# A change to a kernel

A Trainium2 kernel in Tile. Each change is traced through the code before it is run; then its result is given, and at the end why.

## The inputs

From the reference program:

~~~python
D_MODEL = 1024
BATCH = 1
SEQ = 1024
DEPTH = 1
D_FF = 2816
HEAD_DIM = 64
NSA_HEADS = 8
NSA_KV_GROUPS = 2
NSA_HPG = NSA_HEADS // NSA_KV_GROUPS
CMP_BLOCK = 32
CMP_STRIDE = 16
CMP_HIDDEN = 256
SEL_BLOCK = 64
SEL_TOP_N = 16
SEL_Q_BLOCK = 64
WINDOW = 512
WIN_Q_BLOCK = 128
FOX_HEADS = 8
FOX_Q_BLOCK = 128
MEM_LEN = 256
MEM_HEADS = 4
MEM_HEAD_DIM = D_MODEL // MEM_HEADS
NUM_BUCKETS = 32
MAX_DISTANCE = 128
RMS_EPS = 1e-6
NEG_INF = -1e30
FORCE_BONUS = 1e4
NSA_Q = NSA_HEADS * HEAD_DIM
NSA_KV = NSA_KV_GROUPS * HEAD_DIM
FOX_W = FOX_HEADS * HEAD_DIM
IN_SPLITS = (NSA_Q, NSA_KV, NSA_KV, NSA_KV, NSA_KV, NSA_KV, NSA_KV, 3 * NSA_HEADS,
             FOX_W, FOX_W, FOX_W, FOX_HEADS, D_MODEL, D_MODEL)
IN_WIDTH = NSA_Q + 6 * NSA_KV + 3 * NSA_HEADS + 3 * FOX_W + FOX_HEADS + 2 * D_MODEL
kernel_name = 'hybrid_nsa_fox_macaron'
~~~

The reference program's inputs, by name, type and shape:

~~~text
x: float32 [1, 1024, 1024]
mem: float32 [1, 256, 1024]
rel_bias_table: float32 [32, 8]
ffn1_norm: float32 [1, 1024]
ffn1_w_gate: float32 [1, 1024, 2816]
ffn1_w_up: float32 [1, 1024, 2816]
ffn1_w_down: float32 [1, 2816, 1024]
mix_norm: float32 [1, 1024]
mix_w_in: float32 [1, 1024, 4896]
mix_b_forget: float32 [1, 8]
cmp_pos_k: float32 [1, 32, 64]
cmp_pos_v: float32 [1, 32, 64]
cmp_k_w1: float32 [1, 2048, 256]
cmp_k_w2: float32 [1, 256, 64]
cmp_v_w1: float32 [1, 2048, 256]
cmp_v_w2: float32 [1, 256, 64]
w_up_nsa: float32 [1, 512, 1024]
w_up_fox: float32 [1, 512, 1024]
mix_w_out: float32 [1, 1024, 1024]
mem_q_norm: float32 [1, 1024]
mem_kv_norm: float32 [1, 1024]
mem_w_q: float32 [1, 1024, 1024]
mem_w_kv: float32 [1, 1024, 2048]
mem_w_o: float32 [1, 1024, 1024]
ffn2_norm: float32 [1, 1024]
ffn2_w_gate: float32 [1, 1024, 2816]
ffn2_w_up: float32 [1, 1024, 2816]
ffn2_w_down: float32 [1, 2816, 1024]
final_norm: float32 [1024]
~~~

## The kernel

This version passes the check below. Parts that the changes do not touch are left out, as marked.

~~~python
import math
from contextlib import ExitStack
import numpy as np
import concourse.bass as bass
import concourse.tile as tile
from concourse import mybir
from concourse.masks import make_identity
F32 = mybir.dt.float32
F32R = mybir.dt.float32r
BF16 = mybir.dt.bfloat16
AF = mybir.ActivationFunctionType
ALU = mybir.AluOpType
# ... lines 13 to 15 left out
P = 128
S = 1024
D = 1024
NT = S // P
KC = D // P
# ... lines 21 to 37 left out
    def col(key, w, c0, n=P):
# ... lines 39 to 56 left out
    for j, (k0, k1) in enumerate(((0, 3), (3, 6), (6, 8))):
# ... lines 58 to 94 left out
def _arrays(inputs):
# ... lines 96 to 109 left out
    return {k: np.ascontiguousarray(v) for k, v in arrays.items()}, index
# ... lines 111 to 120 stand in the diff
        self.on, self.run, self.after, self.uses = on, run, after, uses
        self.rank, self.delay, self.table = rank, delay, table
        self.heirs, self.missing = [], len(after)
        self.engine = self.start = self.end = None
        for a in after:
            a.heirs.append(self)
        for u in uses:
            u.users += 1
class Plan:
# ... lines 130 to 137 stand in the diff
        acc = [(x, False) for x in reads] + [(x, True) for x in writes]
        acc = [(x if isinstance(x, tuple) else (x, None), w) for x, w in acc]
        for (b, key), w in acc:
            for k, o, ww in b.log:
# ... lines 142 to 147 left out
                uses[id(b)] = b
# ... lines 149 to 155 stand in the diff
    @staticmethod
    def lag(a, b):
        if a == b:
            return {"DVE": 128.0, "ACT": 142.0}.get(a, 0.0)
        return 200.0 if a == "PE" else 235.0 if b == "PE" else 75.0 if a == "POOL" else 170.0 if b == "POOL" else 135.0
# ... lines 161 to 173 stand in the diff
        free = dict.fromkeys(("PE", "ACT", "DVE", "POOL", "SP"), 0.0)
        table = None
        ready = [o for o in self.ops if not o.missing]
        by_rank, low, done = sorted(self.ops, key=lambda o: o.rank), 0, []
        while len(done) < len(self.ops):
# ... lines 179 to 196 left out
            if o.table and o.table != table:
                table, cost = o.table, cost + 1300.0
            o.start, o.engine, o.end = t, e, t + cost + o.delay
            free[e] = t + cost
# ... lines 201 to 214 stand in the diff
            for h in o.heirs:
                h.missing -= 1
                if not h.missing:
                    ready.append(h)
        self.total = max(o.end for o in done)
# ... lines 220 to 241 stand in the diff
        return [self.t[hf][s][k // 2]()[:, (k % 2) * 512 + a:(k % 2) * 512 + b] for s in range(2)]
class Forms:
    SUMS = {1: ((0, 0), (1, 1), 1), 2: ((0, 0),), 3: ((0, 1), (1, 1), -1), 4: ((1, 0), (0, 0), -1), 5: ((1, 1),),
# ... lines 245 to 251 stand in the diff
        return [self.t[i][s][k // 2]()[:, (k % 2) * 512:(k % 2) * 512 + 512] for s in range(2)]
class Block:
    def __init__(self, ctx, tc, io, index):
# ... lines 255 to 271 left out
        self.pools = {n: pool(n, k, **({"space": PSUM} if n == "ps" else {})) for n, k in POOLS.items()}
        self.plan = Plan(POOLS, TAGS)
        self.r, self.rate = 0.0, 1.0
        self.turn = Buf(None, None)
# ... lines 276 to 288 stand in the diff
    def act(self, n, run, reads, writes, count=1, sbuf=False, acc=False, table=None, rank=None, hold=()):
        ns = 0.833 * n + 53 * count + sbuf * 40 + 93 * acc
        self.plan.op({"ACT": ns}, lambda _: run(), reads, writes, self.r if rank is None else rank, table=table,
                     hold=hold)
    def dve(self, ns, run, reads, writes, rank=None, delay=0.0):
        self.plan.op({"DVE": ns}, lambda _: run(), reads, writes, self.r if rank is None else rank, delay)
    def pool(self, ns, run, reads, writes, rank=None):
        self.plan.op({"POOL": ns}, lambda _: run(), reads, writes, self.r if rank is None else rank)
    def dma(self, nbytes, run, reads, writes, rank=None):
        self.plan.op({"SP": max(60.0, nbytes / 350.0)}, lambda _: run(), reads, writes,
                     self.r if rank is None else rank, 2000.0)
    def mm3(self, out, a, b, first, last, more=False):
        mm = self.nc.tensor.matmul
        mm(out, a[0], b[0], start=first, stop=False, skip_group_check=more)
        mm(out, a[0], b[1], start=False, stop=False, skip_group_check=more)
        mm(out, a[1], b[0], start=False, stop=last, skip_group_check=more)
# ... lines 305 to 307 left out
    def split(self, n, src, hi, lo, reads, wh, wl, scale=None, count=1, rank=None, sbuf=False):
        nc = self.nc
        def f():
            for s, h in zip(src(), hi()):
                if scale is None:
                    nc.scalar.copy(h, s)
                else:
                    nc.scalar.activation(h, s, AF.Copy, scale=scale)
        def g():
            for s, h, l in zip(src(), hi(), lo()):
                if scale is None:
                    nc.vector.tensor_sub(l, s, h.bitcast(F32))
                else:
                    nc.vector.scalar_tensor_tensor(l, s, scale, h.bitcast(F32), op0=ALU.mult, op1=ALU.subtract)
        self.act(n, f, reads, wh, count=count, rank=rank, sbuf=sbuf, hold=[b[0] if isinstance(b, tuple) else b for b in wl])
        self.dve(1.04 * n + 70 * count, g, list(reads) + list(wh), wl, rank=rank)
    def weight(self, key, lead=14.0):
        nc = self.nc
        raw, hi, lo = self.buf("wr"), self.buf("w", F32R), self.buf("w", F32R)
# ... lines 327 to 331 left out
    def gain(self, name, lead=20.0):
# ... lines 333 to 341 left out
        key = lambda j: j if parts > 1 else None
# ... lines 343 to 370 left out
        hf, off = t // 4, (t % 4) * P
        put = lambda s, k: H.t[hf][s][k // 2]().rearrange("p (k t) -> p k t", k=2)[:, :, off:off + P]
        self.norm_T(x, g, put, lambda s, j: H.t[hf][s][2 * j:2 * j + 2], t % 4)
    def proj(self, key, hT, evac, lead=14.0):
        w = self.weight(key, lead)
        for hf in range(2):
            ps = self.buf("mm")
# ... lines 378 to 384 stand in the diff
    def sum_on(self, n, out, a, b, sign, reads, writes, rank=None):
        nc = self.nc
        op = ALU.add if sign > 0 else ALU.subtract
        self.dve(1.04 * n + 70, lambda: nc.vector.tensor_tensor(out(), a(), b(), op=op), reads, writes, rank)
    def left_sums(self, key0, key1, lead=12.0):
        nc = self.nc
        raw = [self.buf("wa") for _ in range(2)]
        for b, key in zip(raw, (key0, key1)):
# ... lines 393 to 396 left out
        def make(i):
            parts, rank = self.LEFT[i], self.r - lead
            w, src = self.buf("wf", F32R), [raw[ij[0]] for ij in parts[:2]]
            if len(parts) == 1:
                val, rd = lambda: quarter(parts[0]), src
            else:
                t = self.buf("ws")
                self.sum_on(512, t, lambda: quarter(parts[0]), lambda: quarter(parts[1]), parts[2], src, [t], rank)
                val, rd = t, [t]
            self.act(512, lambda: nc.scalar.copy(w()[:, 0:512], val()), rd, [(w, 0)], sbuf=True, rank=rank + 3)
            self.dve(603, lambda: nc.vector.tensor_sub(w()[:, 512:1024], val(), w()[:, 0:512].bitcast(F32)),
                     rd + [(w, 0)], [(w, 1)], rank=rank + 3)
            return w
        return make
    def seven(self, key0, key1, F, use, apart=False):
        nc = self.nc
        make = self.left_sums(key0, None if apart else key1)
        x, y, z = (self.buf("z") for _ in range(3))
        vt = self.buf("vt")
        v, d = lambda: vt()[:, 0:512], lambda: vt()[:, 512:1024]
        def product(i, bank, first):
            w = make(i)
            for k in range(4):
# ... lines 420 to 439 stand in the diff
        use(1, 1, d, [(vt, 1)])
        product(7, z, False)
        self.dve(603, lambda: sub(v, z), [z], [(vt, 0)])
        use(0, 0, v, [(vt, 0)])
    def norm_forms(self, x, g, F, t):
        nc, off, half = self.nc, (t % 4) * P, t // 4
        xn = self.buf("xn")
        self.rms(x, g, xn, slack=1000.0)
        raw = F.raw[t] = self.buf("R" if half else "xs")
        for j in range(2):
# ... lines 450 to 453 left out
            self.pe(436, tr, [xn], [ps])
# ... lines 455 to 460 stand in the diff
            src = [(F.raw[4 * ij[1] + t % 4], ij[0]) for ij in parts[:2]]
# ... lines 462 to 467 left out
            put = lambda s, i=i: [F.t[i][s][a]().rearrange("p (k t) -> p k t", k=2)[:, :, off:off + P] for a in range(2)]
# ... lines 469 to 474 stand in the diff
        def parts(c):
            sg = [self.buf("sg") for _ in range(2)]
            at = lambda i, j, sg=sg: sg[i]()[:, j * 512:j * 512 + 512]
            def gate(i, j, view, reads, sg=sg, at=at):
                self.act(512, lambda: nc.scalar.activation(at(i, j), view(), AF.Silu), reads, [(sg[i], j)], table="silu")
# ... lines 480 to 483 left out
            for i, parts in self.LEFT.items():
# ... lines 485 to 493 left out
                self.dma(262144, lambda i=i, c=c, val=val: nc.sync.dma_start(gd[i]()[c], val()), rd, [(gd[i], c)])
# ... lines 495 to 503 stand in the diff
                s = early[c][j] if c < AHEAD else next(rows[c])
                for _ in s:
                    pass
            next(rows[c])
        return gd
    def ffn_down(self, n, gd, x, done):
        nc, H = self.nc, NFF // 2
        R = {i: v for i, v in Forms.SUMS.items()}
# ... lines 512 to 516 left out
        def load(i, k, m, lead=10.0):
# ... lines 518 to 534 left out
            for b, tag in ((raw, "gf"), (src[0], "df")):
# ... lines 536 to 540 left out
                made.append(hl)
            return made
        def stage(i, bank, first, evac):
            def one(k, q, t, g, w):
# ... lines 545 to 551 stand in the diff
                if k < H - 3:
# ... lines 553 to 582 left out
    def memory_kv(self, lead):
# ... lines 584 to 586 left out
        mT = [[self.buf("mT", F32R) for _ in range(2)] for _ in range(2)]
# ... lines 588 to 596 left out
        at = lambda k, a, b: [mT[s][k // 4]()[:, (k % 4) * 256 + a:(k % 4) * 256 + b] for s in range(2)]
        def keys(c):
            w, ps, kt = self.weight(("mk", c)), self.buf("mm"), self.buf("cc", F32R)
            for j in range(2):
# ... lines 601 to 607 stand in the diff
        def values(ch):
            mT = [[self.buf("mT", F32R) for _ in range(2)] for _ in range(2)]
            for s, j in ((s, j) for j in range(2) for s in range(2)):
                self.dma(524288, lambda s=s, j=j: nc.sync.dma_start(mT[s][j]().bitcast(F32), md[s][j]()), [md[s][j]], [mT[s][j]],
# ... lines 612 to 614 left out
            for j in range(4):
                w = self.weight(("mv", ch, j))
                for t in range(2):
                    def run(j=j, t=t, w=w):
                        for q in range(2):
# ... lines 620 to 626 stand in the diff
                for s in range(2):
                    self.dma(262144, lambda s=s, t=t, vt=vt: nc.sync.dma_start(self.vd[ch][t]()[:, s, :], vt[s]().bitcast(F32)),
                             [vt[s]], [(self.vd[ch][t], s)])
        return [lambda c=c: keys(c) for c in range(8)] + [lambda ch=ch: values(ch) for ch in range(2)]
    def compress(self, hT):
# ... lines 632 to 636 left out
        blocks = []
        self.compressed = kcc, vcs
        for which in "kv":
            kc = [self.buf("kc") for _ in range(2)]
            def clear(kc=kc):
# ... lines 642 to 661 stand in the diff
            pos, w2r = self.buf("cs"), self.buf("cs")
            w2 = self.buf("cs", F32R)
            self.dma(8192, lambda wi=wi, pos=pos: nc.sync.dma_start(pos()[:, 0:16], io["pos"][wi]), [], [pos], self.r - 20)
# ... lines 665 to 683 left out
            for j in range(4):
                w1 = self.weight(("c" + which, j))
                def run(j=j, w1=w1, fl=fl, ph=ph):
                    for q in range(4):
# ... lines 688 to 694 stand in the diff
            def cube(v=v, u=u):
                nc.vector.tensor_mul(u(), v(), v())
                nc.vector.tensor_scalar(u(), u(), 0.044715, 1.0, op0=ALU.mult, op1=ALU.add)
# ... lines 698 to 715 left out
                def run(po=po, wv=wv, hv=hv):
                    for q in range(2):
                        self.mm3(po()[0:64, 0:P], wv(q), hv(q, 0, P), q == 0, q == 1)
# ... lines 719 to 727 left out
                    def run(g=g, po=po, wv=wv, hv=hv):
                        for q in range(2):
                            self.mm3(po()[0:64, 0:64], hv(q, 64 * g, 64 * g + 64), wv(q), q == 0, q == 1)
# ... lines 731 to 742 left out
        ps = self.buf("mm")
# ... lines 744 to 750 left out
    def small_columns(self, hT, V):
        nc = self.nc
        self.gate = self.keep([P, NT, 24], "gate")
        area = self.buf("area")
        gf = lambda: area()[:, 0:NT * 32].rearrange("p (t n) -> p t n", n=32)
        ws = [self.weight(("sv", j)) for j in range(3)]
        for t in range(NT):
            ps = self.buf("mm")
            off = (t % 4) * P
            for j, (k0, k1) in enumerate(((0, 3), (3, 6), (6, 8))):
                def run(t=t, k0=k0, k1=k1, off=off, ps=ps):
# ... lines 762 to 768 stand in the diff
                       [ps], vb, vb, count=4)
            self.act(32, lambda t=t, ps=ps: nc.scalar.copy(gf()[:, t, :], ps()[:, 2 * P:VW]), [ps], [(area, t)])
        gate = self.gate
# ... lines 772 to 808 left out
        ps, pt = self.buf("mm"), self.buf("mm")
        flat = lambda t: t.rearrange("p h b -> p (h b)")
# ... lines 811 to 819 left out
    def proj_q(self, key, hT, Q, hi_at, **k):
        def evac(hf, ps):
            sl = slice(hf * 512, hf * 512 + 512)
            for e in range(2):
                h0 = hi_at[e]
                self.split(512, lambda e=e: [ps()[64 * e:64 * e + 64, :]], lambda e=e, h0=h0: [Q[e]()[h0:h0 + 64, sl]],
                           lambda e=e, h0=h0: [Q[e]()[64 - h0:128 - h0, sl]], [ps], [(Q[e], hf)], [(Q[e], hf)], scale=-0.125)
        self.proj(key, hT, evac, **k)
# ... lines 828 to 849 left out
        def evac(hf, ps):
            vt, pt = self.buf("t"), self.buf("mm")
            self.act(512, lambda: nc.scalar.copy(vt(), ps()), [ps], [vt])
            def tr():
                for q in range(4):
                    self.tr(pt()[:, q * P:(q + 1) * P], vt()[:, q * P:(q + 1) * P])
            self.pe(436, tr, [vt], [pt])
            for e in range(2):
                v = lambda s, e=e: [V[e]()[:, hf * 512:hf * 512 + 512].rearrange("p (t n) -> p t n", n=P)[:, :, 64 * s:64 * s + 64]]
                self.split(256, lambda e=e: [pt().rearrange("p (q h d) -> p q h d", h=2, d=64)[:, :, e, :]],
                           lambda v=v: v(0), lambda v=v: v(1), [pt], [(V[e], hf)], [(V[e], hf)])
# ... lines 861 to 864 left out
        def evac(hf, ps):
            t = self.buf("t")
            self.act(512, lambda: nc.scalar.activation(t(), ps(), AF.Tanh, scale=0.5), [ps], [t], table="exp")
            self.dma(262144, lambda: nc.sync.dma_start(self.gd[name][c]()[:, hf * 512:hf * 512 + 512], t()),
                     [t], [(self.gd[name][c], hf)])
        self.proj(key, hT, evac, **k)
    def group(self, kind, i, nb, r, Q, K1, K2, V, bias, out, unit, last=True, k0=0, mask=None, cmp=None, gate=None):
        nc = self.nc
        mm = nc.tensor.matmul
        rank = self.r
        pe = lambda ns, run, reads, writes: self.plan.op({"PE": ns}, lambda _: run(), reads, writes, rank)
        keys = lambda bs, b: [(x, h) for x in bs for h in range((b + 3) // 4)]
        p, m, l = [self.buf("p") for _ in range(2)], [self.buf("sm") for _ in range(2)], self.buf("sm")
        total = 0.0
        row = [nb[e] * P for e in range(2)]
        z = lambda e: p[e]()[:, 896:960]
        for e in range(2):
# ... lines 882 to 887 left out
            for j, (b, w) in enumerate(pieces):
                end = j == len(pieces) - 1
                st = self.buf("s")
                def scores(e=e, b=b, w=w, end=end, st=st):
                    q = Q[e]()[:, i[e] * P:(i[e] + 1) * P]
                    c = max(2, w) * P
                    ks = slice((k0 + b) * P, (k0 + b) * P + c)
                    mm(st()[:, 0:c], q, K1()[:, ks], start=True, stop=False)
# ... lines 896 to 902 stand in the diff
                    def masked(w=w, st=st):
# ... lines 904 to 917 left out
            def exps(e=e, j=len(pieces) - 1):
                nc.scalar.activation(p[e]()[:, 0:row[e]], p[e]()[:, 0:row[e]], AF.Exp, bias=m[e]()[:, j:j + 1], scale=-1.0,
                                     accum_out=l()[:, e:e + 1])
                if cmp:
                    nc.scalar.activation(z(e), z(e), AF.Exp, bias=m[e]()[:, 2:3], scale=-1.0, accum_out=l()[:, 2 + e:3 + e])
# ... lines 923 to 931 stand in the diff
                    nc.scalar.activation(p[e]()[:, 0:row[e]], p[e]()[:, 0:row[e]], AF.Copy, scale=l()[:, e:e + 1])
# ... lines 933 to 944 left out
        pv = unit["pv"]
        for j, (b0, n) in enumerate(banks):
# ... lines 947 to 957 left out
            def prod(b0=b0, n=n, j=j, hi=hi, lo=lo, blocks=blocks):
                for b in range(n):
                    v = cmp[2]() if blocks else V()[:, (k0 + b0 + b) * P:(k0 + b0 + b + 1) * P]
                    stop = last and j == len(banks) - 1 and b == n - 1
# ... lines 962 to 969 stand in the diff
                for j in range(2):
                    nc.scalar.copy(t()[0:64, j * 256:j * 256 + 256], pv()[64 * j:64 * j + 64, 0:256])
# ... lines 972 to 981 left out
    def ttr_min(self, out, a, b, init, acc):
        self.nc.vector.tensor_tensor_reduce(out=out, in0=a, in1=b, op0=ALU.add, op1=ALU.min,
                                            scale=1.0, scalar=init, accum_out=acc)
# ... lines 985 to 991 stand in the diff
        nc = self.nc
        gates = self.gates
        u = lambda tag, n=2: [self.buf(tag, F32R) for _ in range(n)]
        self.oc = []
        def gate(n):
            keys = [gates.pop(0) for _ in range(min(n, len(gates)))]
            return [lambda k=k: self.proj_gate(k, hT) for k in keys]
# ... lines 999 to 1009 left out
        for c in range(4):
            r0 = self.r
            bias, be = [self.buf("b") for _ in range(2)], self.buf("be")
# ... lines 1013 to 1025 stand in the diff
                com = dict(kind="nsa", i=(i, i), r=64 * g, Q=Q, unit=unit, bias=bias, out=(oc, i))
                self.group(nb=(i + 1, i + 1), K1=K[0][0][g], K2=K[0][1][g], V=V[0][g], last=False,
                           gate=lambda i=i, h=h: self.gate()[:, i, 8 + h:10 + h], **com)
# ... lines 1029 to 1036 left out
        for j in range(4):
            r0, cur, work = self.r, fox, []
            if j < 3:
                fox, work = fox_set(j + 1)
# ... lines 1041 to 1048 stand in the diff
                self.dma(524288, lambda j=j, e=e, cb=cb: nc.sync.dma_start(cb(), self.cd()[2 * j + e:2 * j + e + 1, :].to_broadcast([P, S])),
                         [self.cd], [cb], self.r - 6)
# ... lines 1051 to 1073 left out
        nc, src = self.nc, self.oc[c]
# ... lines 1075 to 1082 left out
    def up(self, name, gname, c, o, w, put):
# ... lines 1084 to 1086 left out
        for hf in range(2):
            sl = slice(hf * 512, hf * 512 + 512)
            ps = self.buf("mm")
            for k in range(4):
# ... lines 1091 to 1097 stand in the diff
            more()
# ... lines 1099 to 1116 left out
                def put(hf, c=c):
                    v, va, sl = self.buf("v"), self.va[c], slice(hf * 512, hf * 512 + 512)
                    def more():
                        self.pool(1200, lambda: nc.gpsimd.tensor_add(v(), v(), va()[:, sl]), [(va, hf)], [v])
                        self.split(512, lambda: [v()], lambda: [y.at(hf, c)[0]], lambda: [y.at(hf, c)[1]], [v],
                                   [(y.t[hf][0][c // 2], c % 2)], [(y.t[hf][1][c // 2], c % 2)], scale=0.5)
                    return v, [v], more
                self.up("ub", "gb", c, o, w, put)
        return y
    def out_proj(self, name, y, x, done, halves=(range(NT),)):
        nc = self.nc
        for ts, ch in ((ts, ch) for ts in halves for ch in range(2)):
            ws = [self.weight((name, ch, j), 16.0 - 4 * j) for j in range(4)]
            for t in ts:
                po, hf, off = self.buf("acc"), t // 4, (t % 4) * P
                for k in range(KC):
# ... lines 1133 to 1139 stand in the diff
                self.dve(602, add, [po], [(x[t], ch)])
                if ch == 1:
                    done(t)
    def cross(self, hT):
        nc = self.nc
        qs = [[self.buf("q", F32R) for _ in range(2)] for _ in range(8)]
        raw = [[self.buf("or") for _ in range(4)] for _ in range(2)]
        def project(c):
            def evac(hf, ps):
                sl = slice(hf * 512, hf * 512 + 512)
                self.split(512, lambda: [ps()], lambda: [qs[c][0]()[:, sl]], lambda: [qs[c][1]()[:, sl]],
                           [ps], [(qs[c][0], hf)], [(qs[c][1], hf)], scale=-0.0625)
            self.proj(("mq", c), hT, evac)
        def head(h):
# ... lines 1154 to 1161 left out
            for hf in range(2):
                pts = [self.buf("T") for _ in range(2)]
                for q in range(4):
                    tok = slice((4 * hf + q) * P, (4 * hf + q + 1) * P)
                    ps, p, st = self.buf("s"), self.buf("px"), self.buf("sm")
                    def scores(ps=ps, tok=tok):
# ... lines 1168 to 1174 stand in the diff
                        p()[:, 0:256], ps()[:, 0:256], AF.Exp, bias=st()[:, 0:1], scale=-1.0, accum_out=st()[:, 1:2]),
                        [ps], [p, st], acc=True, table="exp")
                    self.dve(85, lambda st=st: nc.vector.reciprocal(st()[:, 2:3], st()[:, 1:2]), [], [st])
# ... lines 1178 to 1193 left out
                for j in range(2):
                    po = self.buf("mm")
                    for b in range(2):
# ... lines 1197 to 1203 stand in the diff
                    self.plan.op({"ACT": 480, "DVE": 602}, out, [po], [(o, j)], self.r)
        r = self.r
        for c in range(2):
            project(c)
# ... lines 1208 to 1215 stand in the diff
        for hf in range(2):
            for h in range(4):
                self.split(1024, lambda hf=hf, h=h: [raw[hf][h]()], lambda hf=hf, h=h: [o.t[hf][0][h]()],
                           lambda hf=hf, h=h: [o.t[hf][1][h]()], [raw[hf][h]], [o.t[hf][0][h]], [o.t[hf][1][h]])
        return o
    def run(self):
        nc, io = self.nc, self.io
        xd = [self.dram([P, D], f"xd{t}") for t in range(NT)]
        self.gd = {n: [self.dram([P, S], f"{n}{c}") for c in range(8)] for n in ("ga", "gb")}
        late = [4, 5, 6, 7, 0, 1, 2, 3]
        def load(src, reads=None, order=range(NT), lead=16.0, step=1.0):
# ... lines 1227 to 1231 left out
        def then(x, name, store, H, norm):
            g = self.gain(name)
            def done(t):
                if store:
                    self.dma(524288, lambda: nc.sync.dma_start(xd[t](), x[t]()), [x[t]], [xd[t]])
                norm(x[t], g, H, t)
            return H, done
        self.r = -20.0
        keys = self.memory_kv(0.0)
        values = [keys.pop(), keys.pop()][::-1]
# ... lines 1242 to 1247 left out
        F = Forms(self, "F")
# ... lines 1249 to 1254 left out
        self.load_x = lambda order: load(lambda t: io["x"][t], order=order)
# ... lines 1256 to 1275 stand in the diff
        y = self.combine_b()
        x = load(lambda t: xd[t](), xd)
        hT3, done = then(x, "mem_q_norm", True, Halves(self, "h"), self.norm_into)
# ... lines 1279 to 1281 left out
        F, done = then(x, "ffn2_norm", True, Forms(self, "F"), self.norm_forms)
        self.out_proj("mo", o, x, done, (late,))
        gd = self.ffn_up("2", F)
# ... lines 1285 to 1288 left out
        def final(t):
# ... lines 1290 to 1292 left out
            for j in range(parts):
                self.dma(P * n * 4, lambda j=j: nc.sync.dma_start(io["out"][t][:, j * n:(j + 1) * n], out()[:, j * n:(j + 1) * n]),
                         [(out, j if parts > 1 else None)], [])
        self.load_x = lambda order: load(lambda t: xd[t](), xd, order=order)
# ... lines 1297 to 1304 stand in the diff
    io = {}
    for name, a in arrays.items():
        io[name] = nc.dram_tensor(f"in_{name}_dram", a.shape, mybir.dt.from_np(a.dtype), kind="ExternalInput").ap()
    io["out"] = nc.dram_tensor("out_0_dram", (NT, P, D), F32, kind="ExternalOutput").ap()
# ... lines 1309 to 1319 left out
~~~

## The check

Each version is built for the chip and then run in the instruction-level simulator with its race detector on. The run must end, and the outputs must be finite and agree with the reference within bounds. A version can fail by a data race, a semaphore race, a deadlock, NaN or inf, wrong values, a read of memory that it has not written, or a refusal by the build. The simulator fills memory that was never written with NaN and refuses most reads of bytes that still belong to an earlier tile. Tile gives a tile its slot at its first write; tiles of one tag take their slots in the order in which the code first writes them, while other ready work may be reordered; a deadlock over slots is found when the kernel is built. The race detector takes semaphore waits and drains, with what follows from them, as order. Queue order serves between TensorE's matmuls and transposes, except in the row-tile case below; on another engine it does not order a compute instruction's write after an earlier compute instruction's read, whatever the distance. It also counts as data races, when nothing orders them, two engines on one PSUM bank and 32-partition quadrant, reads included; two matmuls from different row tiles of one tiling mode into one bank and quadrant; and two Pool instructions in which different Q7 cores both read or both write the same 16 partitions, the cores being counted from each operand's start partition. A wait on an engine's compute instruction covers its earlier compute instructions. Most reads of SBUF or PSUM bytes last written under another tensor's name are refused, padding included.

## Change 1, to the kernel above

~~~diff
--- before.py
+++ after.py
@@ -111,10 +111,10 @@
 class Buf:
     def __init__(self, tag, make):
         self.tag, self.make, self.tile = tag, make, None
-        self.users, self.open, self.until, self.log = 0, False, 0.0, []
+        self.users, self.open, self.until, self.log, self.slot = 0, False, 0.0, [], None
     def __call__(self):
         if self.tile is None:
-            self.tile = self.make()
+            self.tile = self.make(self.slot)
         return self.tile
 class Op:
     def __init__(self, on, run, after, uses, rank, delay, table):
@@ -130,8 +130,8 @@
     AHEAD, NEAR = 110.0, 12.0
     KEEP = {"u": 6, "h": 2, "ps": 1, "sm": 4}
     def __init__(self, pools, caps):
-        self.pools = {n: [0.0] * k for n, k in pools.items()}
-        self.caps = {t: (n, [0.0] * k) for t, (n, k) in caps.items()}
+        self.pools = {n: [(0.0, j) for j in range(k)] for n, k in pools.items()}
+        self.caps = {t: (n, [(0.0, j) for j in range(k)]) for t, (n, k) in caps.items()}
         self.ops = []
     def op(self, on, run, reads=(), writes=(), rank=0.0, delay=0.0, table=None, hold=()):
         after, uses = {}, {}
@@ -149,7 +149,7 @@
         o = Op(on, run, list(after.values()), list(uses.values()), rank, delay, table)
         for (b, key), w in acc:
             if w:
-                b.log = [e for e in b.log if key is not None and e[0] != key and e[1] is not o]
+                b.log = [e for e in b.log if key is not None and e[0] != key]
             b.log.append((key, o, w))
         self.ops.append(o)
         return o
@@ -161,13 +161,15 @@
     def room(self, o, far):
         t, n = 0.0, {}
         for u in o.uses:
-            if not u.open:
+            if u.open:
+                t = max(t, u.since)
+            else:
                 pool, cap = self.caps[u.tag]
                 for key, free in ((pool, self.pools[pool]), ("." + u.tag, cap)):
                     k = n.get(key, 0)
                     if len(free) <= k + (self.KEEP.get(key, 0) if far else 0):
                         return None
-                    t = max(t, free[k])
+                    t = max(t, free[k][0])
                     n[key] = k + 1
         return t
     def order(self, eps=60.0):
@@ -201,14 +203,14 @@
             for u in o.uses:
                 pool, cap = self.caps[u.tag]
                 if not u.open:
-                    u.open = True
-                    self.pools[pool].pop(0)
+                    u.open, u.since = True, t
+                    u.slot = self.pools[pool].pop(0)[1]
                     cap.pop(0)
                 u.users -= 1
                 u.until = max(u.until, o.end + 200.0)
                 if not u.users:
                     for f in (self.pools[pool], cap):
-                        f.append(u.until)
+                        f.append((u.until, u.slot))
                         f.sort()
             ready.remove(o)
             done.append(o)
@@ -220,22 +222,26 @@
         return sorted(done, key=lambda o: o.start)
 TAGS = {
     "x": ("u", 8), "h": ("u", 16), "w": ("u", 10), "wr": ("u", 3), "g": ("u", 8), "xn": ("u", 4), "gain": ("u", 2),
-    "Q": ("u", 4), "K1": ("u", 4), "K2": ("u", 6), "V": ("u", 4), "b": ("u", 3), "p": ("u", 4), "area": ("u", 1),
-    "kc": ("u", 4), "flat": ("u", 2), "fl": ("u", 4), "mT": ("u", 4), "m": ("u", 1),
+    "Q": ("u", 4), "K1": ("u", 4), "K2": ("u", 6), "V": ("u", 4), "b": ("u", 3), "p": ("u", 5), "area": ("u", 1),
+    "kc": ("u", 4), "kr": ("u", 3), "flat": ("u", 2), "fl": ("u", 4), "mT": ("u", 4), "m": ("u", 1),
     "oc": ("u", 2), "raw": ("u", 2), "o": ("u", 16), "va": ("u", 8), "tg": ("u", 2), "kv": ("u", 4),
     "q": ("u", 8), "or": ("u", 8),
     "F": ("u", 28), "R": ("u", 4), "wa": ("u", 4), "wf": ("u", 6), "sg": ("u", 4), "vt": ("u", 4),
     "da": ("u", 6), "dg": ("u", 3), "df": ("u", 6), "gf": ("u", 6), "vb": ("u", 2), "xs": ("u", 4),
     "sil": ("h", 3), "gu": ("h", 3), "pt": ("h", 4), "t": ("h", 2), "be": ("h", 1), "v": ("h", 2), "cs": ("h", 4),
     "px": ("h", 4), "ct": ("h", 6), "cc": ("h", 2), "ws": ("h", 4), "gs": ("h", 3), "fs": ("h", 4),
-    "s": ("ps", 3), "T": ("ps", 2), "pv": ("ps", 1), "mm": ("ps", 4), "acc": ("ps", 4),
+    "s": ("ps", 3), "T": ("ps", 2), "pv": ("ps", 1), "mm": ("ps", 3), "acc": ("ps", 4),
     "z": ("ps", 6), "y": ("ps", 8), "T4": ("ps", 4),
     "sm": ("sm", 24),
 }
 POOLS = {"u": 46, "h": 8, "ps": 8, "sm": 24}
 class Halves:
-    def __init__(self, blk, tag):
-        self.t = [[[blk.buf(tag, F32R) for _ in range(KC // 2)] for _ in range(2)] for _ in range(2)]
+    def __init__(self, blk, tag, F=None):
+        new = lambda n: [[blk.buf(tag, F32R) for _ in range(n)] for _ in range(2)]
+        if F is None:
+            self.t = [new(KC // 2) for _ in range(2)]
+        else:
+            self.t = [[a + b for a, b in zip(F.t[2], new(2))], [a + b for a, b in zip(new(2), F.t[5])]]
     def bufs(self, hf, k):
         return [self.t[hf][s][k // 2] for s in range(2)]
     def at(self, hf, k, a=0, b=512):
@@ -245,7 +251,7 @@
             6: ((0, 0), (0, 1), 1), 7: ((1, 0), (1, 1), 1)}
     def __init__(self, blk, tag):
         self.t = {i: [[blk.buf(tag, F32R) for _ in range(2)] for _ in range(2)] for i in self.SUMS}
-        self.raw = {}
+        self.raw, self.kept = {}, None
     def bufs(self, i, k):
         return [self.t[i][s][k // 2] for s in range(2)]
     def at(self, i, k):
@@ -276,13 +282,13 @@
     def buf(self, tag, dtype=F32):
         pool = TAGS[tag][0]
         n = {"u": 1024, "h": 512, "ps": 512, "sm": 8}[pool]
-        return Buf(tag, lambda: self.pools[pool].tile([P, n], dtype, name=tag, tag=pool, bufs=POOLS[pool]))
+        return Buf(tag, lambda slot: self.pools[pool].tile([P, n], dtype, name=tag, tag=f"{pool}{slot}", bufs=1))
     def dram(self, shape, name):
         t = self.dr.tile(shape, F32, name=name)
-        return Buf(None, lambda: t)
+        return Buf(None, lambda _: t)
     def keep(self, shape, name, dtype=F32):
         t = self.const.tile(shape, dtype, name=name)
-        return Buf(None, lambda: t)
+        return Buf(None, lambda _: t)
     def pe(self, ns, run, reads, writes):
         self.plan.op({"PE": ns}, lambda _: run(), reads, writes, self.r)
         self.r += ns * self.rate / 1000
@@ -378,7 +384,7 @@
             for k in range(KC):
                 def run(hf=hf, k=k, ps=ps):
                     self.mm3(ps(), [z()[:, k * P:(k + 1) * P] for z in w], hT.at(hf, k), k == 0, k == KC - 1)
-                self.pe(648, run, list(w) + hT.bufs(hf, k), [ps])
+                self.pe(681, run, list(w) + hT.bufs(hf, k), [ps])
             evac(hf, ps)
     LEFT = {1: ((0, 0), (1, 1), 1), 2: ((1, 0), (1, 1), 1), 3: ((0, 0),), 4: ((1, 1),), 5: ((0, 0), (0, 1), 1),
             6: ((0, 0), (1, 0), -1), 7: ((1, 1), (0, 1), -1)}
@@ -420,20 +426,22 @@
                 def run(k=k):
                     self.mm3(bank(), [w()[:, s * 512 + k * P:s * 512 + (k + 1) * P] for s in range(2)], F.at(i, k),
                              first and k == 0, k == 3, not first)
-                self.pe(648, run, [w] + F.bufs(i, k), [bank])
+                self.pe(681, run, [w] + F.bufs(i, k), [bank])
         sub = lambda out, b: nc.vector.tensor_sub(out(), v(), b())
         product(3, z, True)
         self.act(512, lambda: nc.scalar.copy(v(), z()), [z], [(vt, 0)])
+        if apart:
+            yield
         product(5, z, False)
         use(0, 1, z, [z])
-        yield
         if apart:
+            yield
             make = self.left_sums(key0, key1)
         product(4, y, True)
         self.dve(603, lambda: nc.vector.tensor_add(v(), y(), v()), [y], [(vt, 0)])
+        product(1, x, True)
         product(2, y, False)
         use(1, 0, y, [y])
-        product(1, x, True)
         self.dve(603, lambda: nc.vector.tensor_add(v(), x(), v()), [x], [(vt, 0)])
         product(6, y, False)
         self.dve(603, lambda: sub(d, y), [y, (vt, 0)], [(vt, 1)])
@@ -455,6 +463,10 @@
             def out(en, ps=ps, j=j):
                 (nc.scalar.copy if en == "ACT" else nc.vector.tensor_copy)(raw()[:, j * 512:j * 512 + 512], ps())
             self.plan.op({"ACT": 480, "DVE": 602}, out, [ps], [(raw, j)], self.r)
+        if F.kept:
+            d, j = F.kept[half], 1 - half
+            self.dma(262144, lambda: nc.sync.dma_start(
+                d()[:, :, off:off + P], raw()[:, j * 512:j * 512 + 512].rearrange("p (k t) -> p k t", k=4)), [(raw, j)], [(d, t % 4)])
         part = lambda ij: F.raw[4 * ij[1] + t % 4]()[:, ij[0] * 512:ij[0] * 512 + 512]
         for i in (5, 3) if half else (4, 2, 1, 6, 7):
             parts, rank = F.SUMS[i], self.r + LATER.get(i, 0.0)
@@ -469,6 +481,68 @@
             view = lambda val=val: [val()[:, a * 256:a * 256 + 256].rearrange("p (k t) -> p k t", k=2) for a in range(2)]
             self.split(512, view, lambda p=put: p(0), lambda p=put: p(1), rd, [(b, t % 4) for b in F.t[i][0]],
                        [(b, t % 4) for b in F.t[i][1]], count=2, sbuf=True, rank=rank)
+    def mix_pairs(self, F, pairs, ahead):
+        nc = self.nc
+        self.raw = {}
+        def maker(keys):
+            dst = []
+            for n, c in keys:
+                if n in ("ga", "gb"):
+                    dst.append(self.gd[n][c])
+                else:
+                    self.raw[n, c] = self.dram([P, S], f"raw_{n}{c}")
+                    dst.append(self.raw[n, c])
+            def use(i, j, view, reads):
+                d, gate = dst[i], keys[i][0] in ("ga", "gb")
+                put = lambda src: nc.sync.dma_start(d()[:, j * 512:j * 512 + 512], src)
+                if not gate and i == j:
+                    self.dma(262144, lambda: put(view()), reads, [(d, j)])
+                    return
+                t = self.buf("t")
+                if gate:
+                    self.act(512, lambda: nc.scalar.activation(t(), view(), AF.Tanh, scale=0.5), reads, [t], table="exp")
+                else:
+                    self.act(512, lambda: nc.scalar.copy(t(), view()), reads, [t])
+                self.dma(262144, lambda: put(t()), [t], [(d, j)])
+            return use
+        gens = [self.seven(a, b, F, maker((a, b)), n < ahead) for n, (a, b) in enumerate(pairs)]
+        for g in 2 * gens[:ahead]:
+            next(g)
+        for g in gens:
+            for _ in g:
+                pass
+    def plain(self, F):
+        hT = Halves(self, "h", F)
+        for half in range(2):
+            for a in range(2):
+                raw, w = self.buf("wr"), [hT.t[half][s][a + (0 if half else 2)] for s in range(2)]
+                self.dma(524288, lambda half=half, a=a, raw=raw: self.nc.sync.dma_start(
+                    raw().rearrange("p (k t) -> p k t", k=2), F.kept[half]()[:, 2 * a:2 * a + 2, :]), [F.kept[half]], [raw], self.r - 14)
+                self.split(1024, lambda raw=raw: [raw()], lambda w=w: [w[0]()], lambda w=w: [w[1]()], [raw], [w[0]], [w[1]],
+                           rank=self.r - 8, sbuf=True)
+        return hT
+    def load_rows(self, name, e, lead=12.0, rank=None):
+        raw, d = self.buf("kr"), self.raw[name]
+        r = self.r - lead if rank is None else rank
+        for a in range(2):
+            self.dma(262144, lambda a=a: self.nc.sync.dma_start(raw()[64 * a:64 * a + 64, :], d()[64 * e:64 * e + 64, :]), [d],
+                     [(raw, a)], r)
+        return raw, r + 4
+    def load_k(self, name, K1, K2):
+        for e in range(2):
+            raw, r = self.load_rows(name, e)
+            self.split(1024, lambda raw=raw: [raw()], lambda e=e: [K1[e]()], lambda e=e: [K2[e]()], [raw], [K1[e]], [K2[e]],
+                       rank=r, sbuf=True)
+    def load_q(self, name, Q, hi_at, lead=14.0):
+        nc = self.nc
+        for e in range(2):
+            raw, r = self.load_rows(name, e, lead)
+            lo = slice(64 - hi_at[e], 128 - hi_at[e])
+            self.act(1024, lambda raw=raw, e=e: nc.scalar.activation(Q[e](), raw(), AF.Copy, scale=-0.125), [raw], [Q[e]],
+                     sbuf=True, rank=r)
+            self.dve(1135, lambda raw=raw, e=e, lo=lo: nc.vector.scalar_tensor_tensor(
+                Q[e]()[lo, :], raw()[lo, :], -0.125, Q[e]()[lo, :].bitcast(F32), op0=ALU.mult, op1=ALU.subtract),
+                [raw], [Q[e]], rank=r)
     def ffn_up(self, n, F, between={}):
         nc, H = self.nc, NFF // 2
         gd = {i: self.dram([H, P, 512], f"gd{n}_{i}") for i in self.LEFT}
@@ -495,9 +569,8 @@
             yield
         rows = [parts(c) for c in range(H)]
         early = {c: [next(rows[c]) for _ in range(2)] for c in range(AHEAD)}
-        for c in range(AHEAD):
-            for s in early[c]:
-                next(s)
+        for s in 2 * sum(early.values(), []):
+            next(s)
         for c in range(H):
             between.get(c, lambda: None)()
             for j in range(2):
@@ -545,7 +618,7 @@
                 def run():
                     self.mm3(bank[t](), [b()[:, q * 512 + t * P:q * 512 + (t + 1) * P] for b in g],
                              [b()[:, q * 512:q * 512 + 512] for b in w], first and k == 0, k == H - 1, not first)
-                self.pe(648, run, g + w, [bank[t]])
+                self.pe(681, run, g + w, [bank[t]])
             held = []
             for k, m in groups:
                 g, w = load(i, k, m)
@@ -601,7 +674,7 @@
                 def run(j=j):
                     for k in range(4 * j, 4 * j + 4):
                         self.mm3(ps()[:, 0:256], [z()[:, k * P:(k + 1) * P] for z in w], at(k, 0, 256), k == 0, k == KC - 1)
-                self.pe(1308, run, list(w) + [mT[s][j] for s in range(2)], [ps])
+                self.pe(1440, run, list(w) + [mT[s][j] for s in range(2)], [ps])
             self.split(256, lambda: [ps()[:, 0:256]], lambda: [kt()[:, 0:256]], lambda: [kt()[:, 256:512]], [ps], [(kt, 0)], [(kt, 1)])
             self.dma(262144, lambda: nc.sync.dma_start(self.kd[c]().rearrange("p s n -> p (s n)"), kt().bitcast(F32)),
                      [kt], [self.kd[c]])
@@ -620,7 +693,7 @@
                             k = 2 * j + q
                             self.mm3(pv[t](), at(k, t * P, t * P + P), [z()[:, q * 512:q * 512 + 512] for z in w],
                                      k == 0, k == KC - 1)
-                    self.pe(1296, run, list(w) + [mT[s][j // 2] for s in range(2)], [pv[t]])
+                    self.pe(1362, run, list(w) + [mT[s][j // 2] for s in range(2)], [pv[t]])
             for t in range(2):
                 vt = [self.buf("cc", F32R) for _ in range(2)]
                 self.split(512, lambda t=t: [pv[t]()], lambda vt=vt: [vt[0]()], lambda vt=vt: [vt[1]()], [pv[t]], [vt[0]], [vt[1]])
@@ -642,20 +715,11 @@
                 for g in range(2):
                     nc.gpsimd.memset(kc[g]()[64:P, S - 1:S], 0.0)
             self.pool(200, clear, [], [(b, "end") for b in kc])
-            def evac(hf, ps, kc=kc):
-                for g in range(2):
-                    for e in range(2):
-                        def run(en, g=g, e=e):
-                            src, dst = ps()[64 * g:64 * g + 64, :], kc[g]()[64 * e:64 * e + 64, :]
-                            if e == 0:
-                                src, dst = src, dst[:, hf * 512:hf * 512 + 512]
-                            elif hf == 0:
-                                src, dst = src[:, 1:512], dst[:, 0:511]
-                            else:
-                                dst = dst[:, 511:1023]
-                            (nc.scalar.copy if en == "ACT" else nc.vector.tensor_copy)(dst, src)
-                        self.plan.op({"ACT": 480, "DVE": 602}, run, [ps], [(kc[g], (hf, e))], self.r)
-            self.proj((which + "c", 0), hT, evac)
+            d = self.raw[which + "c", 0]
+            for g in range(2):
+                for e in range(2):
+                    self.dma(262144, lambda g=g, e=e, kc=kc, d=d: nc.sync.dma_start(
+                        kc[g]()[64 * e:64 * e + 64, 0:S - e], d()[64 * g:64 * g + 64, e:S]), [d], [(kc[g], e)], self.r - 10)
             blocks.append(kc)
         def chain(wi, which):
             kc = blocks[wi]
@@ -688,7 +752,7 @@
                         a = 4 * j + q
                         self.mm3(ph()[:, 0:256], [z()[:, (a % 8) * P:(a % 8 + 1) * P] for z in fl[a // 8]],
                                  [z()[:, q * 256:(q + 1) * 256] for z in w1], a == 0, a == 15)
-                self.pe(1308, run, list(w1) + fl[j // 2], [ph])
+                self.pe(1440, run, list(w1) + fl[j // 2], [ph])
             vu = self.buf("cs")
             v, u = (lambda vu=vu: vu()[:, 0:256]), (lambda vu=vu: vu()[:, 256:512])
             self.act(256, lambda v=v, ph=ph: nc.scalar.copy(v(), ph()[:, 0:256]), [ph], [(vu, 0)])
@@ -762,7 +826,7 @@
                     for k in range(k0, k1):
                         w = [z()[:, (k - k0) * VW:(k - k0 + 1) * VW] for z in ws[k0 // 3]]
                         self.mm3(ps()[:, 0:VW], hT.at(t // 4, k, off, off + P), w, k == 0, k == KC - 1)
-                self.pe(370 * (k1 - k0), run, list(ws[j]) + sum([hT.bufs(t // 4, k) for k in range(k0, k1)], []), [ps])
+                self.pe(400 * (k1 - k0), run, list(ws[j]) + sum([hT.bufs(t // 4, k) for k in range(k0, k1)], []), [ps])
             v4 = lambda s, t=t: [V[j // 2][j % 2]()[:, t * P + 64 * s:t * P + 64 * s + 64] for j in range(4)]
             vb = [(V[j // 2][j % 2], t // 4) for j in range(4)]
             self.split(256, lambda ps=ps: [ps()[:, 64 * j:64 * j + 64] for j in range(4)], lambda v=v4: v(0), lambda v=v4: v(1),
@@ -896,7 +960,7 @@
                     mm(st()[:, 0:c], q, K2()[:, ks], start=False, stop=True)
                     if cmp and end:
                         mm(st()[:, 448:512], q.bitcast(F32), cmp[0](), start=True, stop=True)
-                ns = 2 * max(w * P, 256) / 2.4 + 6 + (110 if cmp and end else 0)
+                ns = 2 * max(w * P, 256) / 2.4 + 27 + (110 if cmp and end else 0)
                 total += ns
                 pe(ns, scores, keys([K1, K2], k0 + b + max(2, w)) + [(Q[e], i[e] // 4)] + ([cmp[0]] if cmp else []), [st])
                 if mask is not None and (end if kind == "fox" else j == 0):
@@ -923,9 +987,9 @@
             self.act(row[e] + (80 if cmp else 0), exps, [m[e]], [p[e], (l, e)], count=4 if cmp else 2, sbuf=True, acc=2 if cmp else 1,
                      table="exp", rank=rank)
         k = 4 if cmp else 2
-        self.dve(82, lambda: nc.vector.reciprocal(l()[:, 0:k], l()[:, 0:k]), [], [l], rank)
+        self.dve(100, lambda: nc.vector.reciprocal(l()[:, 0:k], l()[:, 0:k]), [], [l], rank)
         if gate is not None:
-            self.dve(70, lambda: nc.vector.tensor_mul(l()[:, 0:k], l()[:, 0:k], gate()), [self.gate], [l], rank)
+            self.dve(100, lambda: nc.vector.tensor_mul(l()[:, 0:k], l()[:, 0:k], gate()), [self.gate], [l], rank)
         for e in range(2):
             def scale(en, e=e):
                 if en == "ACT":
@@ -962,8 +1026,8 @@
                     for y in (hi, lo):
                         mm(pv()[:, 0:256], v, y()[:, b * 256:b * 256 + 256], start=unit["fresh"], stop=stop and y is lo)
                         unit["fresh"] = False
-            pe(218 * n, prod, [hi, lo] + ([cmp[2]] if blocks else keys([V], k0 + b0 + n)), [pv])
-            total += 436 * n
+            pe(240 * n, prod, [hi, lo] + ([cmp[2]] if blocks else keys([V], k0 + b0 + n)), [pv])
+            total += 458 * n
         if last:
             t, (oc, key) = self.buf("t"), out
             def halves():
@@ -985,7 +1049,7 @@
     def side(self, r0, r1, work):
         d = (r1 - r0) / max(1, len(work))
         for n, f in enumerate(work):
-            self.r, self.rate = r0 + n * d, d / 10.4
+            self.r, self.rate = r0 + n * d, d / 10.9
             f()
         self.r, self.rate = r1, 1.0
     def attention(self, hT, kcs, Q, K, V):
@@ -1013,13 +1077,15 @@
             self.r = r0 - 6
             self.bias_tile(c, bias, be)
             if c < 3:
-                Qn, h0 = u("Q"), 64 * ((c + 1) // 2)
-                work = [lambda: self.proj_q(("qn", c + 1), hT, Qn, (h0, h0))]
+                Qn, h0, work = u("Q"), 64 * ((c + 1) // 2), []
+                self.r = r0 + 45.0
+                self.load_q(("qn", c + 1), Qn, (h0, h0))
+                self.r = r0
             else:
                 fox, work = fox_set(0)
             work += gate(GATES[c])
-            r1 = r0 + 49.0 + 10.4 * len(work)
-            self.r, self.rate = r0, (r1 - r0) / 49.0
+            r1 = r0 + 51.0 + 10.9 * len(work)
+            self.r, self.rate = r0, (r1 - r0) / 51.0
             oc, g, h = self.buf("oc"), c // 2, 2 * c
             for i in range(NT):
                 k0, unit = max(0, i - 4), {}
@@ -1041,8 +1107,8 @@
             else:
                 work = self.combine_a()
             work += gate(GATES[4 + j])
-            r1 = r0 + 26.0 + 10.4 * len(work)
-            self.r, self.rate = r0, (r1 - r0) / 26.0
+            r1 = r0 + 27.0 + 10.9 * len(work)
+            self.r, self.rate = r0, (r1 - r0) / 27.0
             oc = self.buf("oc")
             for e in range(2):
                 cb = self.buf("b")
@@ -1091,7 +1157,7 @@
                 def run(k=k, ps=ps, sl=sl):
                     at = ((c % 2) * 4 + k) * P
                     self.mm3(ps(), [z()[:, at:at + P] for z in w], [z()[:, sl] for z in o[k]], k == 0, k == 3)
-                self.pe(648, run, list(w) + o[k], [ps])
+                self.pe(681, run, list(w) + o[k], [ps])
             dst, wr, more = put(hf)
             self.dve(602, lambda ps=ps, sl=sl, dst=dst: nc.vector.scalar_tensor_tensor(
                 dst(), tg()[:, sl], 1.0, ps(), op0=ALU.add, op1=ALU.mult), [ps, tg], wr)
@@ -1133,7 +1199,7 @@
                     def run(k=k, po=po, hf=hf, off=off, ws=ws):
                         self.mm3(po(), y.at(hf, k, off, off + P),
                                  [z()[:, (k % 2) * 512:(k % 2) * 512 + 512] for z in ws[k // 2]], k == 0, k == KC - 1)
-                    self.pe(648, run, list(ws[k // 2]) + y.bufs(hf, k), [po])
+                    self.pe(681, run, list(ws[k // 2]) + y.bufs(hf, k), [po])
                 def add(t=t, ch=ch, po=po):
                     xs = x[t]()[:, ch * 512:ch * 512 + 512]
                     nc.vector.tensor_add(xs, po(), xs)
@@ -1168,7 +1234,7 @@
                         for j in range(2):
                             self.mm3(ps()[:, 0:256], [z()[:, tok] for z in qs[2 * h + j]],
                                      [kt()[:, j * 512 + s * 256:j * 512 + s * 256 + 256] for s in range(2)], j == 0, j == 1)
-                    self.pe(654, scores, [(z, hf) for j in range(2) for z in qs[2 * h + j]] + [kt], [ps])
+                    self.pe(720, scores, [(z, hf) for j in range(2) for z in qs[2 * h + j]] + [kt], [ps])
                     self.dve(340, lambda ps=ps, st=st: nc.vector.tensor_reduce(st()[:, 0:1], ps()[:, 0:256], axis=AX, op=ALU.min),
                              [ps], [st])
                     self.act(256, lambda ps=ps, p=p, st=st: nc.scalar.activation(
@@ -1197,7 +1263,7 @@
                         def prod(j=j, b=b, po=po, pt=pt):
                             self.mm3(po(), [vt()[:, b * 512 + s * 256 + j * P:b * 512 + s * 256 + (j + 1) * P] for s in range(2)],
                                      [z() for z in pt[b]], b == 0, b == 1)
-                        self.pe(648, prod, [vt] + pt[b], [po])
+                        self.pe(681, prod, [vt] + pt[b], [po])
                     o = raw[hf][h]
                     def out(en, j=j, po=po, o=o):
                         (nc.scalar.copy if en == "ACT" else nc.vector.tensor_copy)(o()[:, j * 512:j * 512 + 512], po())
@@ -1208,8 +1274,8 @@
         for h in range(4):
             r0 = self.r
             nxt = [lambda c=c: project(c) for c in (2 * h + 2, 2 * h + 3) if c < 8]
-            r1 = r0 + 12.6 + 10.4 * len(nxt)
-            self.r, self.rate = r0, (r1 - r0) / 12.6
+            r1 = r0 + 13.5 + 10.9 * len(nxt)
+            self.r, self.rate = r0, (r1 - r0) / 13.5
             head(h)
             self.side(r0, r1, nxt)
         o = Halves(self, "h")
@@ -1256,20 +1322,26 @@
         gd = self.ffn_up("1", F, {2: values[0], 3: values[1]})
         x = []
         self.r += 170.0
-        hT2, done = then(x, "mix_norm", True, Halves(self, "h"), self.norm_into)
+        F = Forms(self, "F")
+        F.kept = [self.dram([P, 4, 512], f"kept{j}") for j in range(2)]
+        F, done = then(x, "mix_norm", True, F, self.norm_forms)
         self.r -= 170.0
         self.ffn_down("1", gd, x, done)
         K = [[[self.buf(n, F32R) for _ in range(2)] for n in ("K1", "K2")] for _ in range(2)]
         V = [[self.buf("V", F32R) for _ in range(2)] for _ in range(2)]
         Q = [self.buf("Q", F32R) for _ in range(2)]
+        pairs = [(("ga", 0), ("ga", 1)), (("ga", 2), ("ga", 3)), (("kc", 0), ("vc", 0)), (("ks", 0), ("kw", 0)),
+                 (("qn", 0), ("qn", 1)), (("qn", 2), ("qn", 3))] + [(("gb", 2 * j), ("gb", 2 * j + 1)) for j in range(NB)]
+        self.mix_pairs(F, pairs, MAHEAD)
+        self.gates = [("ga", c) for c in range(4, 8)] + [("gb", c) for c in range(2 * NB, 8)]
+        hT2 = self.plain(F)
         chains = self.compress(hT2)
-        for n, k in zip(("ks", "kw"), K):
-            self.proj_k((n, 0), hT2, *k)
         chains[0]()
         self.small_columns(hT2, V)
         chains[1]()
-        self.proj_q(("qn", 0), hT2, Q, (0, 0))
-        self.gates = [("ga", c) for c in range(8)] + [("gb", c) for c in range(8)]
+        for n, k in zip(("ks", "kw"), K):
+            self.load_k((n, 0), *k)
+        self.load_q(("qn", 0), Q, (0, 0))
         for _ in range(G0):
             self.proj_gate(self.gates.pop(0), hT2)
         self.attention(hT2, self.compressed, Q, K, V)
@@ -1297,8 +1369,8 @@
         self.ffn_down("2", gd, x, final)
         for o in self.plan.order():
             o.run(o.engine)
-GATES = (3, 3, 3, 1, 1, 1, 1, 0)
-G0, AHEAD = 3, 1
+GATES = (4, 4, 3, 1, 0, 0, 0, 0)
+G0, AHEAD, MAHEAD, NB = 0, 2, 2, 0
 LATER = {4: 8.0, 2: 11.0, 1: 14.0, 6: 17.0, 7: 20.0}
 def build(nc, arrays, index):
     import concourse.tile as _tile
~~~

### Trace

**Step 1. The hunks.**
- `Buf`, `Plan`: each buffer gets a slot index from the planner, and `make(self.slot)` uses it. The log filter loses `e[1] is not o`. `room` respects `u.since`.
- `TAGS`: `p` 5, new `kr` 3, `mm` 3. `POOLS` is not altered.
- `Halves` may borrow `F.t[2]` and `F.t[5]`; `Forms` gains `kept`.
- `buf` uses tag `f"{pool}{slot}"` with `bufs=1`.
- `seven`: the yields move, and product 1 goes before product 2.
- `norm_forms` stores half of each transposed tile in `F.kept`.
- New: `mix_pairs`, `plain`, `load_rows`, `load_k`, `load_q`.
- `ffn_up` advances its early generators twice.
- `compress` loads `kc` from DRAM.
- `attention`, `run` and the gate lists are rewired. The remaining hunks change cost numbers.

**Step 2. Can one-slot tags deadlock?** `u.slot = self.pools[pool].pop(0)[1]` takes the slot with the smallest `until`, and `t = max(t, free[k][0])` makes the opener start no earlier. `u.until = max(u.until, o.end + 200.0)` covers every old user, so each old user starts before the new tile's opener. The run order is `sorted(done, key=lambda o: o.start)`, so all of the old tile's accesses are emitted first.

An operation picked later but started earlier than the opener is held by `t = max(t, u.since)`. The sort is stable, so ties keep picking order. First writes on each tag thus follow slot turnover, and no cycle appears. This rests on `start` using the value from `room`; that selection code is left out.

**Step 3. Types and space.** The free lists hold `(float, int)` pairs, which sort. `cap.pop(0)` ignores its index, which is harmless. `u` is 46 slots of 4096 bytes before and after, `h` 8 of 2048, and `ps` 8 single banks. The total does not grow. The `dram` and `keep` lambdas accept one argument.

**Step 4. The log filter.** An operation writing `(b,0)` and then `(b,1)` formerly lost its first entry. Now both stay, so the plan has more dependences. `after` is computed before the append, so no operation depends on itself.

**Step 5. Does `seven` yield as often as it is advanced?** With `apart` there are two yields, after product 3 and after product 5. `for g in 2 * gens[:ahead]: next(g)` advances each of the two generators twice, and the final loop finishes them. Without `apart` there is no yield, and `for _ in g` runs it whole.

In `ffn_up`, `2 * sum(early.values(), [])` holds four generators twice. That needs `apart` true for `c < AHEAD`; the call is left out. Products 3 and 5 use LEFT `(0,0)` and `(0,0)+(0,1)`, so only `key0`, which agrees with `left_sums(key0, None if apart else key1)`.

**Step 6. Arithmetic of `seven`.** z = M3, v = M3, then z = M3+M5 goes to use(0,1). y = M4, v = M3+M4, x = M1, y = M4+M2 goes to use(1,0). v = M1+M3+M4, y gains M6, and d = v−y = M1+M3−M2−M6. The sign of M6 must be tested: LEFT 6 is `(0,0)-(1,0)`, so the product is the negative of the usual M6, and d = M1+M3−M2+M6usual. This is C22. LEFT 7 is `(1,1)-(0,1)`, also negated, so v−z = M1+M4−M5+M7usual, which is C11. Moving product 1 touches another bank only. The reads of y and z are declared before the next accumulation into them.

**Step 7. PSUM use.** Four early generators hold four z banks; finishing one opens x and y, six in all, equal to cap `z` 6 and below 8. In the mix two are held, then four. Whether `ffn_down`'s `y` banks can be starved by two early z banks depends on bank lifetimes that are left out. Caps of `mm` at 3 suffice for the printed holders, which take one or two.

**Step 8. `use` in `mix_pairs`.** For i == j the DMA reads `d` or `v`, both halves of `vt` in SBUF. For (0,1) and (1,0) the view is a PSUM bank, and it is copied into `t` by ScalarE first. The Trainium skill's PSUM page states that DMA cannot touch PSUM; `if not gate and i == j` keeps to that. Gates always go through `t`.

**Step 9. `kept` and `plain`.** For half 0, `j = 1 - half` is 1: channel chunks 4..7 of tokens 0..511. For half 1 it is chunks 0..3. Form 2 is `(0,0)`, chunks 0..3 of the first tokens; form 5 is `(1,1)`, chunks 4..7 of the last. `Halves.t[0]` is `F.t[2] + new`, and `t[1]` is `new + F.t[5]`. `plain` fills indices 2,3 for half 0 and 0,1 for half 1: exactly the new ones.

Each `kept` tensor gets four writes of 128 tokens before it is read. The store lambda binds `d`, `j`, `raw` late, but each call has its own scope and no printed line rebinds them.

**Step 10. Order of tokens.** Forms 1, 6, 7 and 4 read `F.raw` of both halves when `half` is 0, so tiles 4..7 must be normalized first. `ffn_down` chooses that order through its `done` calls; those lines are left out, so this stays unseen.

**Step 11. `load_k` and `load_q`.** Two DMAs put the same 64 rows at partitions 0 and 64. K1 becomes [hi; hi] and K2 [lo; lo]; Q is [hi; lo] or the reverse. q·K1 + q·K2 is the full product either way, so `hi_at` does not matter.

In `load_q`, ScalarE writes all 128 partitions, then VectorE rewrites `lo`, 64:128 for position 0 and 0:64 for 64. Both inputs start in the same quadrant, as the Trainium skill's VectorE page asks. Both write `Q[e]`, so the plan orders them and Tile waits across the engines. Output and input coincide exactly, so no shifted overlap arises.

**Step 12. `compress`.** e=0 fills columns 0..1023 from `d` 0..1023; e=1 fills 0..1022 from 1..1023. `memset(kc[g]()[64:P, S - 1:S], 0.0)` writes the last column. Every byte is written, with the removed evac's shift.

**Step 13. Names and counts.** `raw` holds kc, vc, ks, kw and qn 0..3, and every read names one of these after `mix_pairs`. Gates: ga 0..3 in the pairs, then 4 + 8 = 12 in the list; `GATES` sums to 4+4+3+1 = 12, all popped before `combine_a`. `Qn` takes two of four `Q` slots.

**Step 14. Weighing.** No printed line leads to a fault. The riskiest access is the borrowed and reloaded `hT2`, closed by `a + (0 if half else 2)` against `F.t[2]` and `F.t[5]`. What remains is slot or bank starvation in the planner, or the token order of `ffn_down`, both in unseen lines. The forecast is a pass, with deadlock as the likeliest alternative.

Verdict before the run: it passes the check (chance of passing: 75 in 100).

### Result

The version passed the check. It also gave the right result on a Trainium2 chip.

## Why change 1 passed

A near version deadlocked:

~~~text
DeadlockException: Deadlock detected!
Tile kc_6554 (needed by I-6555, InstMemset from kernel.py::714) is waiting for a slot of tag 'u17' of pool 'u' (bufs=1); all of that tag's slots are held by wr_6137.
Tile wf_6576 (needed by I-6577, InstTensorCopy from kernel.py::410) is waiting for a slot of tag 'u11' of pool 'u' (bufs=1); all of that tag's slots are held by kc_6552.
If the tiles on a line above must be live at the same time, raise bufs= for their tag or give some of them another tag.
  line 1387, in kernel: feeds = build(nc, arrays, index)
  line 1379, in build: with _tile.TileContext(nc) as tc, ExitStack() as ctx, tc.manual_schedule():
~~~

From that version to this one:

~~~diff
--- before.py
+++ after.py
@@ -162,5 +162,7 @@
         t, n = 0.0, {}
         for u in o.uses:
-            if not u.open:
+            if u.open:
+                t = max(t, u.since)
+            else:
                 pool, cap = self.caps[u.tag]
                 for key, free in ((pool, self.pools[pool]), ("." + u.tag, cap)):
@@ -202,5 +204,5 @@
                 pool, cap = self.caps[u.tag]
                 if not u.open:
-                    u.open = True
+                    u.open, u.since = True, t
                     u.slot = self.pools[pool].pop(0)[1]
                     cap.pop(0)
~~~

The weakest place is a buffer with several independent first writers. With `tag=f"{pool}{slot}", bufs=1`, Tile can hand a slot over only to the tile the planner chose, so emission order must match the planner's turnover. `room` tests the free lists only for a closed buffer. In `compress`, `clear` writes key "end" of both `kc` tiles and the DMAs write keys 0 and 1. Distinct keys create no dependence, so a `clear` picked after the DMAs had opened both buffers (each DMA writes one) met no slot limit in the near version. On the Pool engine it could receive an earlier start than the opener, and `sorted(done, key=lambda o: o.start)` then emitted it first.

The message fits: `kc_6554`, needed by an InstMemset, waits for 'u17', still held by `wr_6137`, while `wf_6576` waits for 'u11', held by `kc_6552`. Likely `kc_6552` and `kc_6554` are that `clear`'s pair, and the release of `wr_6137` depended on work behind `wf_6576`; the message names neither the opener nor the closing edge.

Here `u.open, u.since = True, t` records the opener's start and `t = max(t, u.since)` holds later-picked users to it. The rule, that no user may be emitted before its slot's turnover, comes from the code and the message.

The trace in hindsight. Step 2 decided it: it named `t = max(t, u.since)` as what holds "An operation picked later but started earlier than the opener", which is exactly what the near version lacks. Step 12 followed the same memset for bytes only.

One false step: step 10 says "Forms 1, 6, 7 and 4 read `F.raw` of both halves". Form 4 is `((1, 0), (0, 0), -1)`, and `F.raw[4 * ij[1] + t % 4]` gives token half 0 for both terms; only 1, 6 and 7 need both halves.

Steps 2, 5, 7 and 10 leaned on left-out lines: the use of `room`, the `apart` call, bank lifetimes and token order. The pass settles those doubts for this build.

To carry over. When a planner fixes each tile's slot and sorts operations by planned start, check every buffer with several independent writers: a writer picked later must not be able to start before the operation that took the slot.
